# A change to a kernel

A Trainium2 kernel in Tile. Each change is traced through the code before it is run; then its result is given, and at the end why.

## The inputs

From the reference program:

~~~python
D_MODEL = 1024
BATCH = 1
SEQ = 512
DEPTH = 2
N_MIXERS = 2
N_GLA_LAYERS = (DEPTH + 1) // 2
N_SWA_LAYERS = DEPTH // 2
GLA_HEADS = 4
GLA_DK = D_MODEL // 2
GLA_DV = D_MODEL
GLA_HK = GLA_DK // GLA_HEADS
GLA_HV = GLA_DV // GLA_HEADS
GLA_GATE_RANK = 16
GLA_GATE_NORMALIZER = 16.0
GLA_CHUNK = 64
GLA_IN = 2 * GLA_DK + 2 * GLA_DV + GLA_GATE_RANK
SWA_HEAD_DIM = 64
SWA_Q_HEADS = D_MODEL // SWA_HEAD_DIM
SWA_GROUP = 8
SWA_KV_HEADS = SWA_Q_HEADS // SWA_GROUP
SWA_WINDOW = 128
SWA_BLOCK = SWA_WINDOW
SWA_IN = (SWA_Q_HEADS + 2 * SWA_KV_HEADS) * SWA_HEAD_DIM
D_FF = 4 * D_MODEL
NORM_EPS = 1e-6
POOL_WINDOWS = (2, 4, 8, 16)
POOL_GROUP = D_MODEL // 8
POOL_WIDTH = POOL_GROUP * len(POOL_WINDOWS)
SSM_D_INNER = D_MODEL
SSM_HEAD_DIM = 64
SSM_HEADS = SSM_D_INNER // SSM_HEAD_DIM
SSM_GROUPS = 2
SSM_STATE = 128
SSM_CONV = 4
SSM_CHUNK = 128
SSM_CONV_DIM = SSM_D_INNER + 2 * SSM_GROUPS * SSM_STATE
EVEN_IN = POOL_WIDTH + SSM_D_INNER + SSM_CONV_DIM + SSM_HEADS
def setup_inputs(seed=0):
    out = dict(first_inputs(seed))
    for name, value in second_inputs(seed + 1).items():
        if name != "x":
            out[name + "_2"] = value
    return out
def setup_inputs(seed=0):
    import zlib
    import numpy as np
    out = dict(_drawn_inputs(seed))
    spreads = {}
    factors = {'gla_b_gate_up': 8.0,
     'swa_sinks': 7.274,
     'pool_scale_2': 3.714,
     'conv_b_2': 8.0,
     'd_skip_2': 8.0,
     'ssm_norm_w_2': 4.522,
     'q_norm_w_2': 8.0,
     'kv_norm_w_2': 5.023,
     'fgate_b_2': 29.944}
    for name, (base, spread) in spreads.items():
        noise = np.random.default_rng([zlib.crc32(name.encode()), seed]).standard_normal(out[name].shape)
        drawn = base * np.exp(spread * noise) if base else spread * noise
        out[name] = __import__('jax').numpy.asarray(drawn.astype(out[name].dtype))
    for name, factor in factors.items():
        out[name] = (out[name] * factor).astype(out[name].dtype)
    return out
~~~

## The kernel

This version passes the check below. Parts that the changes do not touch are left out, as marked.

~~~python
import numpy as np
import concourse.bass as bass
import concourse.tile as tile
from concourse import mybir
F32 = mybir.dt.float32
BF16 = mybir.dt.bfloat16
F32R = mybir.dt.float32r
U32 = mybir.dt.uint32
AF = mybir.ActivationFunctionType
ALU = mybir.AluOpType
P, T, D, NT = 128, 512, 1024, 4
NEG = -1.0e30
ALPHA = 4.0 ** 0.25
GLA_IN, SWA_IN, EVEN_IN, ODD_IN, DFF, DFF2 = 3088, 1280, 3088, 2344, 4096, 2816
def _consts():
    parts, at = [], {}
# ... lines 17 to 19 left out
        at[name] = (sum(p.shape[1] for p in parts), a.shape[1])
        parts.append(b)
    i = np.arange(P)
    same = (i[:, None] // 64) == (i[None, :] // 64)
# ... lines 24 to 43 left out
VCOLS = {}
# ... lines 45 to 54 left out
def _cvec(x):
    out = np.zeros((P, NV), np.float32)
    def put(name, a):
        c0, k = VCOLS[name]
# ... lines 59 to 92 left out
WSHAPES = {"gla_w_in": (1, D, GLA_IN), "gla_w_out": (1, D, D), "swa_w_in": (1, D, SWA_IN), "swa_w_out": (1, D, D),
# ... lines 94 to 97 left out
class Weights:
# ... lines 99 to 107 left out
    def pack(self, x):
        out = {}
        for stream, specs in self.specs.items():
            flat = np.empty(self.size[stream], np.float32)
            o = 0
            for parts, l, rows, ku, w in specs:
                b = np.concatenate([np.asarray(x[s])[l][rows][:, c] for s, c in parts], 1)
# ... lines 115 to 117 left out
            out[stream] = flat
        return out
STREAMS = {"gla_in": ["gla_w_in"], "gla_out": ["gla_w_out"], "swa_in": ["swa_w_in"], "swa_out": ["swa_w_out"],
           "up0": ["mlp_w_up"], "up1": ["mlp_w_up"], "dn0": ["mlp_w_down"], "dn1": ["mlp_w_down"],
           "ev_in": ["even_w_in_2"], "ev_out": ["even_w_out_2"], "od_in": ["odd_w_in_2"], "uq": ["w_uq_2"],
           "ukv": ["w_ukv_2"], "od_out": ["odd_w_out_2"], "gu0": ["ffn_w_gate_2", "ffn_w_up_2"],
# ... lines 124 to 140 left out
class _Rows:
    def __init__(self, tiles):
        self.tiles = tiles
    def __getitem__(self, i):
        return self.tiles[i[1]][(i[0],) + tuple(i[2:])]
class Net:
    def __init__(self, tc, I, out, weights, stack):
        self.tc, self.nc, self.I, self.out, self.W = tc, tc.nc, I, out, weights
        pool = lambda name, bufs, **k: stack.enter_context(tc.tile_pool(name=name, bufs=bufs, **k))
        self.pw = pool("w", 1)
        self.ps = pool("ps", 4, space=bass.MemoryType.PSUM)
        self.pc = pool("c", 1)
        self.n = 0
        self.raws = ["raw", "raw", "wb", "wb"]
        nc = self.nc
        self.const = self.pc.tile([P, CONSTS.shape[1]], F32, name="const")
        self.cv = self.pc.tile([P, NV], F32, name="cv")
        self.selr = self.pc.tile([P, 16], F32R, name="selr")
        self.half = self.pc.tile([P, 8], F32, name="half")
        nc.gpsimd.memset(self.half, -0.5)
        self.x = [self.pc.tile([P, D], F32, name=f"x{t}") for t in range(NT)]
        self.ident = self.cv[:, VCOLS["ident"][0] : VCOLS["ident"][0] + P]
    def c(self, name):
        o, n = CAT[name]
        return self.const[:, o : o + n]
    def swm(self):
        o = CAT["upper"][0]
        return self.const[:, o : o + 1024].rearrange("p (a c) -> p a c", a=2)[:, :, :P]
    def cam(self, n):
        o = CAT["evm"][0]
        return self.const[:, o - n : o]
    def v(self, name, k):
        return self.cv[:, VCOLS[name][0] + k : VCOLS[name][0] + k + 1]
    def nm(self, s):
        self.n += 1
        return f"{s}_{self.n}"
    def bank(self, tag):
        return self.ps.tile([P, 512], F32, tag=tag, name=self.nm("ps" + tag), bufs=4)
    def big(self, dt=F32R):
        return self.pw.tile([P, 8, T], dt, tag="T", name=self.nm("T"), bufs=6)
    def s(self, dt=F32):
        return self.pw.tile([P, 512], dt, tag="s", name=self.nm("s"), bufs=8)
    def w(self, dt=F32):
        return self.pw.tile([P, 512], dt, tag="w", name=self.nm("w"), bufs=12)
    def sm(self, n=16, bufs=12):
        return self.pw.tile([P, 16], F32, tag="sm", name=self.nm("sm"), bufs=bufs)[:, :n]
    def junk(self):
        return self.pw.tile([P, 512], BF16, tag="junk", name=self.nm("junk"), bufs=1)
    def small(self):
        b = self.pw.tile([P, 56], F32, tag="small", name=self.nm("small"), bufs=1)
        r = BROWS.index("small")
        self.nc.gpsimd.dma_start(b, self.I["bvec"][r : r + 1, :56].to_broadcast([P, 56]))
        return b
    def bcast(self, name):
        b = self.pw.tile([P, D], F32, tag="wb", name=self.nm("wb"), bufs=2)
        r = BROWS.index(name)
        self.nc.gpsimd.dma_start(b, self.I["bvec"][r : r + 1, :].to_broadcast([P, D]))
        return b
    def split(self, hi, lo, src, scale=None, bias=None):
        nc = self.nc
        if bias is not None:
            a = nc.scalar.activation(hi, src, AF.Identity, bias=bias)
            b = nc.vector.scalar_tensor_tensor(out=lo, in0=src, scalar=bias, in1=hi.bitcast(F32), op0=ALU.add, op1=ALU.subtract)
        elif scale is not None:
            a = nc.scalar.activation(hi, src, AF.Copy, scale=scale)
            b = nc.vector.scalar_tensor_tensor(out=lo, in0=src, scalar=scale, in1=hi.bitcast(F32), op0=ALU.mult, op1=ALU.subtract)
        else:
            a = nc.scalar.copy(hi, src)
            b = nc.vector.tensor_tensor(out=lo, in0=src, in1=hi.bitcast(F32), op=ALU.subtract)
        return a, b
    def mm(self, out, a, b, first, last):
        self.nc.tensor.matmul(out, a, b, start=first, stop=last)
    def mm3(self, out, ah, al, bh, bl, first, last):
        self.mm(out, ah, bh, first, False)
        self.mm(out, ah, bl, False, False)
        self.mm(out, al, bh, False, last)
    def spare(self):
        t = self.big().rearrange("p a c -> p (a c)")
        return [(t[:, 2048 * i : 2048 * i + 1024], t[:, 2048 * i + 1024 : 2048 * i + 2048]) for i in range(2)]
    def unit(self, stream, parts, l, ks, scale=None, rowmap=None, room=None):
        nc = self.nc
        rows = np.concatenate([np.arange(k * P, (k + 1) * P) for k in ks])
        if rowmap is not None:
            rows = rowmap[rows]
        ku = len(ks)
        off, w = self.W.block(stream, parts, l, rows, ku)
        n = ku * w
        tag = self.raws.pop(0) if self.raws else "raw"
        raw = self.pw.tile([P, 1024], F32, tag=tag, name=self.nm(tag), bufs=2)[:, :n]
        nc.sync.dma_start(raw, self.I["w_" + stream][off : off + P * n].rearrange("(p c) -> p c", p=P))
        if room is None:
            room = [self.pw.tile([P, 1024], F32R, tag=x, name=self.nm(x), bufs=4) for x in ("whi", "wlo")]
        h_, l_ = room
        f = lambda q, a, b: (h_[:, q * w + a : q * w + b], l_[:, q * w + a : q * w + b])
        if scale is None:
            self.split(h_[:, :n], l_[:, :n], raw)
        else:
            for q, k in enumerate(ks):
                self.split(*f(q, 0, w), raw[:, q * w : q * w + w], scale=None if scale is None else scale(k))
        return f
    def units(self, stream, parts, l, korder, scale=None, rowmap=None):
        w = sum(len(c) for _, c in parts)
        ku = 1
        while ku * 2 * w <= 1024 and ku * 2 <= len(korder):
            ku *= 2
# ... lines 246 to 259 stand in the diff
                tok = slice(256 * th, 256 * th + 256)
                for j in range(N):
                    r = self.bank("ga"[j % 2])[: ws[j], :256]
                    for ks, f in us:
                        for q, k in enumerate(ks):
                            self.mm3(r, *f(q, o[j], o[j + 1]), hi[:, k, tok], lo[:, k, tok], k == 0, k == K - 1)
                    evac(j, r, 256 * th, 256 * th + 256)
                    if j in (1, 2):
                        xT.trace(j + 2)
            return
        bs = [self.bank(tag) for _ in tiles]
        for ks, load in us:
            f = load()
            last = ks[-1] == K - 1
            for j, q in [(j, q) for j in range(N) for q in range(len(ks))] if last else [(j, q) for q in range(len(ks)) for j in range(N)]:
                k = ks[q]
                self.mm3(bs[j][: ws[j]], *f(q, o[j], o[j + 1]), hi[:, k], lo[:, k], k == 0, k == K - 1)
                if k == K - 1:
                    evac(j, bs[j][: ws[j]], 0, T)
    def mmt(self, out, act, w, first, last):
        (ah, al), (wh, wl) = act, w
        self.mm(out, ah, wh, first, False)
        self.mm(out, ah, wl, False, False)
        self.mm(out, al, wh, False, last)
    def gemm_b(self, stream, l, parts, xT, evac, scale=None, tokens=False, K=8, tag="g"):
        hi, lo = xT
        us = self.units(stream, parts, l, list(range(K)), scale)
        w = sum(len(c) for _, c in parts)
        def one(b, t, f, q, k):
            tok = slice(t * P, t * P + P)
            self.mmt(b[:, :w], (hi[:, k, tok], lo[:, k, tok]), f(q, 0, w), k == 0, k == K - 1)
            if k == K - 1:
                evac(t, b[:, :w])
        if tokens:
            us_, us = list(us), []
            for i, (ks, load) in enumerate(us_):
                if i % 2 == 0 and i < 4:
                    xT.trace(1 + i // 2)
                us.append((ks, load()))
            xT.rest()
            for t in range(NT):
                b = self.bank("g")
                for i, (ks, f) in enumerate(us):
                    if t > 0 and i == len(us) // 2:
                        xT.trace(t + 2)
                    for q, k in enumerate(ks):
                        one(b, t, f, q, k)
            return
        bs = [self.bank(tag) for _ in range(NT)]
        for ks, load in us:
            f = load()
            last = ks[-1] == K - 1
            for t, q in [(t, q) for t in range(NT) for q in range(len(ks))] if last else [(t, q) for q in range(len(ks)) for t in range(NT)]:
                one(bs[t], t, f, q, ks[q])
    def bias_rows(self, name):
        nc = self.nc
        b = self.pw.tile([P, D], F32R, tag="wb", name=self.nm("wb"), bufs=2)
# ... lines 317 to 325 left out
    def out_gemm(self, stream, src, l, K, act, bound, scale=None, rowmap=None, order1=None, bias=None):
        banks = {}
        for half in range(2):
            order = list(range(K)) if half == 0 or order1 is None else order1
            us = list(self.units(stream, [(src, np.arange(512) + 512 * half)], l, order, scale, rowmap))
# ... lines 331 to 345 left out
            rooms = self.spare() + self.spare() if half else [None]
# ... lines 347 to 355 left out
    def rstd(self, ss, n, eps, cols=1):
        r = self.sm(cols)
        self.nc.gpsimd.tensor_scalar(out=r, in0=ss, scalar1=1.0 / n, scalar2=eps, op0=ALU.mult, op1=ALU.add)
        r2 = self.sm(cols)
        self.nc.gpsimd.tensor_tensor(out=r2, in0=r, in1=self.half[:, :cols], op=ALU.pow)
        return r2
    def sumsq2(self, a, b, both=False):
        nc = self.nc
        ss = self.sm(2)
        for i, src in enumerate((a, b)):
            if both and i == 1:
                nc.vector.tensor_tensor_reduce(out=self.w(), in0=src, in1=src, scale=1.0, scalar=0.0, op0=ALU.mult, op1=ALU.add,
                                               accum_out=ss[:, 1:2])
# ... lines 369 to 373 left out
    def to_xT(self, t, halves, xT):
        nc = self.nc
        hi, lo = xT
        tok = slice(t * P, t * P + P)
        for h in range(2):
# ... lines 379 to 383 left out
            ks = slice(4 * h, 4 * h + 4)
            self.split(hi[:, ks, tok], lo[:, ks, tok], b.rearrange("p (k c) -> p k c", k=4))
    def pre(self, t, xT, norm, both=False):
# ... lines 387 to 407 left out
    def post_ln(self, t, pa, pb, g, b):
# ... lines 409 to 415 left out
        mv = self.sm(2)
# ... lines 417 to 429 left out
        xT = None if nxt == "end" else self.new_xT()
# ... lines 431 to 436 left out
        bound.xT = xT or XT(None, None)
        return bound, xT
    def start(self, norm):
        nc = self.nc
        xT = self.new_xT()
        load = lambda t: nc.sync.dma_start(self.x[t], self.I["x"][t * P : t * P + P, :])
# ... lines 443 to 455 left out
        xT.rest = rest
        return xT
    def ffn(self, xT, kind, l, post, nxt):
        nc = self.nc
        mlp = kind == "mlp"
        K = 32 if mlp else 22
        hs = [self.big(F32) for _ in range(-(-K // 8))]
        h = lambda k: hs[k // 8][:, k % 8]
        scale = (lambda k: self.v(f"mlppre{l}", k)) if mlp else None
        col = lambda n: np.arange(n * P, n * P + P)
        for g in range(8 if mlp else 11):
            if mlp:
                tiles = [("mlp_w_up", col(4 * g + j)) for j in range(4)]
                def evac(j, b, t0, t1):
# ... lines 470 to 472 left out
            else:
                tiles = [(s, col(2 * g + j)) for s in ("ffn_w_gate_2", "ffn_w_up_2") for j in range(2)]
                def evac(j, b, t0, t1):
# ... lines 476 to 482 left out
        src, stream = ("mlp_w_down", f"dn{l}") if mlp else ("ffn_w_down_2", f"fd{l}")
        bs = {(hf, t): self.bank("ga"[hf]) for hf in range(2) for t in range(NT)}
        def one(hf, t, k, ah, al, w):
            tok = slice(t * P, t * P + P)
            self.mmt(bs[hf, t], (ah[:, tok], al[:, tok]), w, k == 0, k == K - 1)
        late, rooms = [], []
        for i in range(K // 2):
            hl = []
            for k in (2 * i, 2 * i + 1):
                hh, ll = self.w(F32R), self.w(F32R)
                self.split(hh, ll, h(k))
                hl.append((hh, ll))
            for hf in range(2):
                if i >= K // 2 - 2 and not rooms:
                    rooms = self.spare()
# ... lines 498 to 512 left out
    def gla(self, xT, post, nxt):
        nc = self.nc
        scale = lambda k: self.v("mixpre0", k)
        src = "gla_w_in"
        ar = np.arange
# ... lines 518 to 521 left out
        oT = self.new_xT()
# ... lines 523 to 549 left out
        def ev_qk(names):
            def ev(j, b, t0, t1):
                kind, h = names[j]
                if kind == "q":
                    nc.vector.scalar_tensor_tensor(out=E[h], in0=b, scalar=float(128 ** -0.5), in1=E[h], op0=ALU.mult, op1=ALU.mult)
                else:
                    nc.vector.tensor_tensor(out=Ei[h], in0=b, in1=Ei[h], op=ALU.mult)
            return ev
        def qk(names):
            tiles = [(src, ar(P) + h * P + (0 if n == "q" else 512)) for n, h in names]
            self.gemm_a("gla_in", 0, tiles, xT, ev_qk(names), scale)
        def v_half(i, tokens=False):
            def ev(t, b):
                nc.scalar.copy(vv[:, t, 512 * i : 512 * i + 512], b)
            self.gemm_b("gla_in", 0, [(src, 1024 + 512 * i + ar(512))], xT, ev, scale, tokens=tokens)
        def g_half(i):
            def ev(t, b):
                nc.scalar.activation(gg[:, t, 512 * i : 512 * i + 512], b, AF.Silu)
            self.gemm_b("gla_in", 0, [(src, 2048 + 512 * i + ar(512))], xT, ev, scale)
        def head(h):
# ... lines 570 to 588 left out
            for n in range(7):
# ... lines 590 to 592 left out
                rows = slice(64 * (n % 2), 64 * (n % 2) + 64)
# ... lines 594 to 601 left out
            at = self.w()
# ... lines 603 to 605 left out
            ss = self.sm(4)
            obs = []
            for t in range(NT):
# ... lines 609 to 612 left out
                tok = slice(t * P, t * P + P)
                self.mm(r, at[:, tok], vv[:, t, hc], True, False)
                if t > 0:
                    self.mm(r, qz[0][:, tok], Sn(2 * t), False, False)
                self.mm(r, qz[1][:, tok], Sn(2 * t + 1), False, True)
                nc.scalar.activation(self.junk()[:, :256], r, AF.Square, accum_out=ss[:, t : t + 1])
            r_ = self.rstd(ss, 256, 1e-6, 4)
            on = []
            for t in range(NT):
                if t % 2 == 0:
                    on.append(self.w())
                c = slice((t % 2) * 256, (t % 2) * 256 + 256)
                nc.vector.scalar_tensor_tensor(out=on[-1][:, c], in0=obs[t // 2][:, c], scalar=r_[:, t : t + 1], in1=gg[:, t, hc], op0=ALU.mult, op1=ALU.mult)
            for j in range(2):
                b = self.bank("a")
                for t in range(NT):
                    c0 = (t % 2) * 256 + j * P
                    nc.tensor.transpose(b[:, t * P : t * P + P], on[t // 2][:, c0 : c0 + P], self.ident)
                self.split(oT[0][:, 2 * h + j], oT[1][:, 2 * h + j], b)
# ... lines 632 to 639 left out
        self.gemm_a("gla_in", 0, [(src, 3072 + ar(16))], xT, ev_glr, scale)
# ... lines 641 to 644 left out
        head(0)
        head(1)
        qk([("q", 2), ("k", 2), ("q", 3), ("k", 3)])
        v_half(1)
        g_half(1)
        head(2)
        head(3)
        bound, xT2 = self.bounder(post, nxt)
        act = lambda k, t: (oT[0][:, k, t * P : t * P + P], oT[1][:, k, t * P : t * P + P])
        self.out_gemm("gla_out", "gla_w_out", 0, 8, act, bound, scale=lambda k: self.v("gnorm", k % 2), order1=[6, 7, 0, 1, 2, 3, 4, 5])
        return xT2
    def swa(self, xT, post, nxt):
        nc = self.nc
        scale = lambda k: self.v("mixpre1", k)
        src = "swa_w_in"
        small = self.small()
# ... lines 661 to 667 stand in the diff
                n = names[j]
                if n == "k":
                    self.split(kh[:, t0:t1], kl[:, t0:t1], b, bias=self.v("swab", 8))
                elif n == "v":
                    vT = self.w()[:, : t1 - t0]
                    nc.scalar.activation(vT, b, AF.Identity, bias=self.v("swab", 9))
# ... lines 674 to 686 stand in the diff
                bk = self.bank("a")
                p = self.s()
                ps.append(p)
                k0 = max(b - 1, 0) * P
                nk = b * P + P - k0
                for hh in range(2):
                    rows = slice(64 * hh, 64 * hh + 64)
                    r = bk[:, 256 * hh : 256 * hh + nk]
                    pr = p[:, 256 * hh : 256 * hh + nk]
                    qs = slice(b * P, b * P + P)
                    self.mm3(r, qh[rows, j, qs], ql[rows, j, qs], kh[rows, k0 : k0 + nk], kl[rows, k0 : k0 + nk], True, True)
                    i = 2 * b + hh
                    m = self.swm() if b else self.c("causal")
                    v = (lambda a: a.rearrange("p (a c) -> p a c", a=2)) if b else (lambda a: a)
                    nc.vector.tensor_tensor_reduce(out=v(pr), in0=v(r), in1=m, scale=-0.125, scalar=nsink[:, 2 * j + hh : 2 * j + hh + 1],
                                                   op0=ALU.add, op1=ALU.min, accum_out=nm[:, i : i + 1])
                    nc.scalar.activation(pr, pr, AF.Exp, scale=-1.0, bias=nm[:, i : i + 1], accum_out=den[:, i : i + 1])
            def norm():
                es = self.sm(8)
                nc.vector.tensor_tensor(out=es.rearrange("p (b h) -> p b h", h=2), in0=nm.rearrange("p (b h) -> p b h", h=2),
# ... lines 707 to 710 left out
                for b in range(4):
                    for hh in range(2):
                        i = 2 * b + hh
                        pr = ps[b][:, 256 * hh : 256 * hh + (256 if b else P)]
                        nc.vector.tensor_scalar(out=pr, in0=pr, scalar1=den[:, i : i + 1], scalar2=None, op0=ALU.mult)
            return ps, [lambda b=b: block(b) for b in range(4)] + [norm]
        def values(j, ps):
            o, pT = [], {}
            def tr(kt):
                nq = 256 if kt < 3 else P
                bk = self.bank("a")
                for hh in range(2):
                    c0 = 256 * hh
                    nc.tensor.transpose(bk[:, c0 : c0 + P], ps[kt][:, c0 + (P if kt else 0) : c0 + (P if kt else 0) + P], self.ident)
                    if kt < 3:
                        nc.tensor.transpose(bk[:, c0 + P : c0 + 256], ps[kt + 1][:, c0 : c0 + P], self.ident)
                pth, ptl = self.w(F32R), self.w(F32R)
                v = lambda a: a.rearrange("p (a c) -> p a c", a=2)[:, :, :nq]
                self.split(v(pth), v(ptl), v(bk))
                pT[kt] = pth, ptl, nq
# ... lines 731 to 748 stand in the diff
        late = []
        def pair(j):
            nonlocal late
            if j < 8:
                ps, steps = scores(j)
# ... lines 754 to 760 stand in the diff
            if j < 6:
                proj([j + 2])
        bound, xT2 = self.bounder(post, nxt)
        act = lambda k, t: (oT[0][:, k, t * P : t * P + P], oT[1][:, k, t * P : t * P + P])
        self.out_gemm("swa_out", "swa_w_out", 0, 8, act, bound, rowmap=SWA_ROWS, order1=[7, 6, 0, 1, 2, 3, 4, 5], bias=bias)
        return xT2
    def even(self, xT, post, nxt):
        nc = self.nc
        src = "even_w_in_2"
        ar = np.arange
        small = self.small()
        tm = lambda a: a.rearrange("p a c -> p (a c)").rearrange("p (t c) -> p t c", t=NT)
        h8 = lambda a: a.rearrange("p (e c) -> p e c", c=64)
        b8 = lambda a: a.unsqueeze(2).to_broadcast([P, 8, 64])
        z, xs, ub = tm(self.big(F32)), None, None
        cst = self.w(F32R)
        identr, evmr, selr = cst[:, 0:128], cst[:, 128:256], self.selr[:64]
        nc.scalar.copy(identr, self.ident)
# ... lines 779 to 782 left out
        dt, da, nacs, eacs, dst, cd, t0_, t1_ = [sc[:, 64 * i : 64 * i + 64] for i in range(8)]
        Bm, Cm, Bt, cbT, prev = {}, {}, {}, {}, {}
        def z_half(i, tokens=False):
            def ev(t, b):
                nc.scalar.activation(z[:, t, 512 * i : 512 * i + 512], b, AF.Silu)
            self.gemm_b("ev_in", 0, [(src, 512 + 512 * i + ar(512))], xT, ev, tokens=tokens)
        def ev_dt(b):
            d = self.w()
            nc.scalar.activation(d[:16], b, AF.Identity, bias=self.v("dtb", 0)[:16])
            p = self.bank("a")
            for t in range(NT):
                nc.tensor.transpose(p[:, 16 * t : 16 * t + 16], d[:16, t * P : t * P + P], self.ident[:16, :16])
# ... lines 795 to 797 left out
            nc.scalar.activation(u, u, AF.Exp, scale=-1.0)
# ... lines 799 to 832 left out
        def ev(names):
            def f(j, b, t0, t1):
                nonlocal xs, ub
                n = names[j]
                if n == "dt":
                    ev_dt(b)
                elif n[0] == "B":
                    g = int(n[1])
                    Bm[g] = self.s()
                    conv(8 + g, b, Bm[g])
                    p = self.bank("a")
                    for t in range(NT):
                        nc.tensor.transpose(p[:, t * P : t * P + P], Bm[g][:, t * P : t * P + P], self.ident)
                    Bt[g] = self.s()
                    nc.scalar.copy(Bt[g], p)
                elif n[0] == "C":
                    g = int(n[1])
                    Cm[g] = self.s()
                    conv(10 + g, b, Cm[g])
                    p = self.bank("a")
                    for t in range(NT):
                        c = slice(t * P, t * P + P)
                        self.mm(p[:, c], Bm[g][:, c], Cm[g][:, c], True, True)
                    cbT[g] = self.w()
                    nc.scalar.copy(cbT[g], p)
                elif n[0] == "x":
                    i = int(n[1])
                    if xs is None:
                        xs = tm(self.big(F32))
                    y = self.w()
                    conv(i, b, y)
                    p = self.bank("a")
                    for t in range(NT):
                        nc.tensor.transpose(p[:, t * P : t * P + P], y[:, t * P : t * P + P], self.ident)
                    nc.scalar.copy(xs[:, :, i * P : i * P + P], p.rearrange("p (t c) -> p t c", t=NT))
                else:
                    if ub is None:
                        ub = self.big(F32)
                    nc.scalar.copy(ub[:, int(n[1])], b)
            return f
        def proj(names):
            base = {"u": 0, "x": 1536, "B": 2560, "C": 2816}
            cols = lambda n: 3072 + ar(16) if n == "dt" else base[n[0]] + P * int(n[1]) + ar(P)
            self.gemm_a("ev_in", 0, [(src, cols(n)) for n in names], xT, ev(names))
        def pools():
            pw = self.w()
# ... lines 879 to 897 left out
        def decays(t, g):
            tok = slice(t * P, t * P + P)
# ... lines 900 to 922 left out
        def chunk(t, g):
            tok = slice(t * P, t * P + P)
# ... lines 925 to 952 left out
        def normed(t):
            tok = slice(t * P, t * P + P)
# ... lines 955 to 957 left out
            for g in range(2):
# ... lines 959 to 963 left out
                ks = slice(4 * g, 4 * g + 4)
# ... lines 965 to 985 left out
        def act(k, t):
            tok = slice(t * P, t * P + P)
# ... lines 988 to 990 left out
    def odd(self, xT, post, nxt):
        nc = self.nc
        src = "odd_w_in_2"
        ar = np.arange
# ... lines 995 to 1000 left out
        ckn = [self.w() for _ in range(2)]
# ... lines 1002 to 1011 left out
        def ev_c(t, b):
            tok = slice(t * P, t * P + P)
# ... lines 1014 to 1016 left out
            ss = self.sm(1)
# ... lines 1018 to 1020 left out
        def fgate():
# ... lines 1022 to 1030 left out
            for r in (0, 64):
                nc.scalar.activation(NF[r : r + 8], p[:8], AF.Copy, scale=-8.0)
# ... lines 1033 to 1036 left out
        def flush():
            nonlocal late
            _weave(order, [], late)
            late = []
        def head(q, k, v, scale, out, row, decay=None):
            nonlocal late
            ps, nm, den = [], self.sm(4), self.sm(4)
            def block(b):
                n = b * P + P
                bk = self.bank("a")[:, :n]
                if decay is not None:
                    rr = slice(row, row + 64)
                    self.mm(bk, selr[rr, decay : decay + 1].to_broadcast([64, P]), NF[rr, :n], True, False)
                self.mm3(bk, *q(b), *k(n), decay is None, True)
                p = self.s()[:, :n]
                ps.append(p)
                nc.vector.tensor_tensor_reduce(out=p, in0=bk, in1=self.cam(n), scale=-scale, scalar=3.0e38, op0=ALU.add, op1=ALU.min,
                                               accum_out=nm[:, b : b + 1])
                nc.scalar.activation(p, p, AF.Exp, scale=-1.0, bias=nm[:, b : b + 1], accum_out=den[:, b : b + 1])
            def norm():
                nc.vector.reciprocal(den, den)
                for b in range(NT):
                    nc.vector.tensor_scalar(out=ps[b], in0=ps[b], scalar1=den[:, b : b + 1], scalar2=None, op0=ALU.mult)
            _weave(order, [lambda b=b: block(b) for b in range(NT)] + [norm], late)
            late = values(ps, v, out, row)
        def values(ps, v, out, row):
            m = 64 if row == 0 else P
            pT, o = {}, []
            def tr(kt):
                n = T - kt * P
                bk = self.bank("a")[:, :n]
                for b in range(kt, NT):
                    nc.tensor.transpose(bk[:, (b - kt) * P : (b - kt) * P + P], ps[b][:, kt * P : kt * P + P], self.ident)
                ph, pl = self.w(F32R)[:, :n], self.w(F32R)[:, :n]
                self.split(ph, pl, bk)
                pT[kt] = ph, pl
            def pv(kt):
                if kt == 0:
                    o.append(self.bank("a"))
                vh, vl = v(kt)
                self.mm3(o[0][:m, kt * P :], vh, vl, *pT[kt], kt == 0, kt == NT - 1)
            end = lambda: self.split(out[0], out[1], o[0][row : row + 64])
# ... lines 1079 to 1173 stand in the diff
            tok = slice(t * P, t * P + P)
            o = oF if k < 4 else oM
            return o[:, k % 4, tok], o[:, 4 + k % 4, tok]
        self.out_gemm("od_out", "odd_w_out_2", 0, 8, act, bound, order1=[6, 7, 0, 1, 2, 3, 4, 5])
        return xT2
def _arrays(x):
    x = {k: np.asarray(v) for k, v in x.items()}
    return {"x": np.ascontiguousarray(x["x"].reshape(T, D)), "consts": CONSTS, "cvec": _cvec(x), "bvec": _bvec(x),
            "wg3": _wg3(x), "poolw": np.ascontiguousarray(x["pool_w_2"][0].transpose(1, 0, 2).reshape(P, 512))}, x
def _wsize(stream):
    n = 0
    for s in STREAMS[stream]:
        _, a, b = WSHAPES[s]
        n += a * b
    return n
def _program(net, parts):
    xT = net.start(parts[0] in ("gla", "mlp0", "swa", "mlp1"))
# ... lines 1191 to 1198 left out
    for i, p in enumerate(parts):
        n = "end" if i + 1 == len(parts) else "norm" if parts[i + 1] in ("mlp0", "swa", "mlp1") else "plain"
        xT = L[p](xT, n)
ALL = ["gla", "mlp0", "swa", "mlp1", "even", "ffn0", "odd", "ffn1"]
def kernel(**inputs):
# ... lines 1204 to 1208 left out
    I = {}
    for k, a in arrays.items():
        I[k] = nc.dram_tensor("in_" + k, a.shape, mybir.dt.from_np(a.dtype), kind="ExternalInput").ap()
    for st in STREAMS:
        I["w_" + st] = nc.dram_tensor("in_w_" + st, (_wsize(st),), F32, kind="ExternalInput").ap()
    out = nc.dram_tensor("out", (T, D), F32, kind="ExternalOutput").ap()
# ... lines 1215 to 1221 left out
~~~

## The check

Each version is built for the chip and then run in the instruction-level simulator with its race detector on. The run must end, and the outputs must be finite and agree with the reference within bounds. A version can fail by a data race, a semaphore race, a deadlock, NaN or inf, wrong values, a read of memory that it has not written, or a refusal by the build. The simulator fills memory that was never written with NaN and refuses most reads of bytes that still belong to an earlier tile. Tile gives a tile its slot at its first write; tiles of one tag take their slots in the order in which the code first writes them, while other ready work may be reordered; a deadlock over slots is found when the kernel is built.

## Change 1, to the kernel above

~~~diff
--- before.py
+++ after.py
@@ -246,14 +246,14 @@
         for i in range(0, len(korder), ku):
             ks = korder[i : i + ku]
             yield ks, lambda room=None, ks=ks: self.unit(stream, parts, l, ks, scale, rowmap, room)
-    def gemm_a(self, stream, l, tiles, xT, evac, scale=None, halves=False, K=8, tag="g"):
+    def gemm_a(self, stream, l, tiles, xT, evac, scale=None, halves=False, K=8, tag="g", rooms=()):
         hi, lo = xT
         us = self.units(stream, tiles, l, list(range(K)), scale)
         ws = [len(c) for _, c in tiles]
         o = [int(v) for v in np.cumsum([0] + ws)]
         N = len(tiles)
         if halves:
-            us = [(ks, load()) for ks, load in us]
+            us = [(ks, load(*rooms[i : i + 1])) for i, (ks, load) in enumerate(us)]
             xT.trace(2)
             xT.rest()
             for th in range(2):
@@ -661,7 +661,11 @@
         nsink = self.sm()
         nc.vector.tensor_scalar(out=nsink, in0=small[:, 0:16], scalar1=-1.0, scalar2=None, op0=ALU.mult)
         qh, ql = self.big(), self.big()
-        kh, kl, vh, vl = [self.w(F32R) for _ in range(4)]
+        kh, kl = self.w(F32R), self.w(F32R)
+        rooms = [None, None] + self.spare()
+        vz = [self.pw.tile([P, 1024], F32R, tag=x, name=self.nm(x), bufs=4) for x in ("whi", "wlo")]
+        for v in vz:
+            nc.gpsimd.memset(v.bitcast(F32), 0.0)
         oT = self.new_xT()
         def ev(names):
             def f(j, b, t0, t1):
@@ -674,13 +678,15 @@
                     p = self.bank("a")[:, : t1 - t0]
                     for c in range(0, t1 - t0, P):
                         nc.tensor.transpose(p[:, c : c + P], vT[:, c : c + P], self.ident)
-                    self.split(vh[:, t0:t1], vl[:, t0:t1], p)
+                    for hh in range(2):
+                        own = lambda a: a.rearrange("p (b c) -> p b c", c=P)[:, :, 64 * hh : 64 * hh + 64]
+                        self.split(*[own(v[:, 512 * hh + t0 : 512 * hh + t1]) for v in vz], own(p))
                 else:
                     self.split(qh[:, n, t0:t1], ql[:, n, t0:t1], b, bias=self.v("swab", n))
             return f
-        def proj(names, halves=False):
+        def proj(names, halves=False, rooms=()):
             cols = lambda n: SWA_K if n == "k" else SWA_V if n == "v" else SWA_Q[n]
-            self.gemm_a("swa_in", 0, [(src, cols(n)) for n in names], xT, ev(names), scale, halves=halves)
+            self.gemm_a("swa_in", 0, [(src, cols(n)) for n in names], xT, ev(names), scale, halves=halves, rooms=rooms)
         def scores(j):
             ps, nm, den = [], self.sm(8), self.sm(8)
             def block(b):
@@ -731,18 +737,14 @@
             def pv(kt):
                 pth, ptl, nq = pT[kt]
                 if kt == 0:
-                    o.extend(self.bank("a") for _ in range(2))
-                ks = slice(kt * P, kt * P + P)
+                    o.append(self.bank("a"))
                 for hh in range(2):
-                    r = o[hh][:, kt * P : kt * P + nq]
+                    r = o[0][:, kt * P : kt * P + nq]
+                    v = [a[:, 512 * hh + kt * P : 512 * hh + kt * P + P] for a in vz]
                     c = slice(256 * hh, 256 * hh + nq)
-                    self.mm(r, vh[:, ks], pth[:, c], kt == 0, False)
-                    self.mm(r, vh[:, ks], ptl[:, c], False, False)
-                    self.mm(r, vl[:, ks], pth[:, c], False, kt == 3)
+                    self.mm3(r, *v, pth[:, c], ptl[:, c], kt == hh == 0, kt == 3 and hh == 1)
             def end():
-                for hh in range(2):
-                    rows = slice(64 * hh, 64 * hh + 64)
-                    self.split(oT[0][rows, j], oT[1][rows, j], o[hh][rows])
+                self.split(oT[0][:, j], oT[1][:, j], o[0])
             return [lambda kt=kt: tr(kt) for kt in range(4)] + [lambda kt=kt: pv(kt) for kt in range(4)] + [end]
         S, T_, V = (lambda i: ("s", i)), (lambda i: ("v", i)), (lambda i: ("v", 4 + i))
         order = [S(0), T_(0), S(1), T_(2), V(0), S(2), T_(1), V(2), S(3), T_(3), V(1), V(3), ("v", 8), S(4)]
@@ -754,7 +756,7 @@
             _weave(order, steps if j < 8 else [], late)
             if j < 8:
                 late = values(j, ps)
-        proj(["k", "v", 0, 1], halves=True)
+        proj(["k", "v", 0, 1], halves=True, rooms=rooms)
         bias = self.bias_rows("swabo")
         for j in range(9):
             pair(j)
@@ -1079,95 +1081,121 @@
             return [lambda kt=kt: tr(kt) for kt in range(NT)] + [lambda kt=kt: pv(kt) for kt in range(NT)] + [end]
         self.gemm_b("od_in", 0, [(src, np.concatenate([2056 + ar(288), 1536 + ar(8)]))], xT, ev_c, tokens=True)
         fgate()
-        fv = self.big()
-        self.gemm_b("od_in", 0, [(src, 1024 + ar(512))], xT, lambda t, b: self.split(fv[:, t], fv[:, 4 + t], b))
-        oF = None
-        def fox_qk(g):
-            d = self.big()
-            names = [(x, 2 * g + i) for i in range(2) for x in (0, 1)]
-            def ev(j, b, t0, t1):
-                at = 4 * (j % 2) + j // 2
-                self.split(d[:, at, t0:t1], d[:, at + 2, t0:t1], b)
-            self.gemm_a("od_in", 0, [(src, 512 * x + P * i + ar(P)) for x, i in names], xT, ev)
-            return d
-        def fox(g, d):
-            for h in range(4 * g, 4 * g + 4):
-                r = 64 * (h % 2)
-                rows, i = slice(r, r + 64), h // 2
-                j = i % 2
-                vc = slice(64 * h, 64 * h + 64) if r == 0 else slice(P * i, P * i + P)
-                head(lambda b, rows=rows, j=j: (d[rows, j, b * P : b * P + P], d[rows, 2 + j, b * P : b * P + P]),
-                     lambda n, rows=rows, j=j: (d[rows, 4 + j, :n], d[rows, 6 + j, :n]),
-                     lambda t, vc=vc: (fv[:, t, vc], fv[:, 4 + t, vc]), 0.125, (oF[rows, i], oF[rows, 4 + i]), r, decay=h)
-        d0 = fox_qk(0)
-        oF = self.big()
-        fox(0, d0)
-        d1 = fox_qk(1)
-        cqs = []
-        def ev_cq(t, b):
-            ss = self.sm(1)
-            nc.scalar.activation(self.junk(), b, AF.Square, accum_out=ss)
-            r = self.rstd(ss, 512, 1e-6)
-            c = self.w()
-            nc.vector.tensor_scalar(out=c, in0=b, scalar1=r, scalar2=None, op0=ALU.mult)
-            cqs.append(c)
-        self.gemm_b("od_in", 0, [(src, 1544 + ar(512))], xT, ev_cq)
-        fox(1, d1)
-        flush()
-        cq = self.big()
-        for t in range(NT):
+        ds, fv, oF, oM = {}, None, None, None
+        def fox_qk(i):
+            if i % 2 == 0:
+                ds[i // 2] = self.big()
+            d, j = ds[i // 2], i % 2
+            def ev(x, b, t0, t1):
+                self.split(d[:, 4 * x + j, t0:t1], d[:, 4 * x + j + 2, t0:t1], b)
+            self.gemm_a("od_in", 0, [(src, 512 * x + P * i + ar(P)) for x in (0, 1)], xT, ev)
+        def fox(h):
+            nonlocal oF
+            if h == 0:
+                oF = self.big()
+            r, i = 64 * (h % 2), h // 2
+            d, rows, j = ds[i // 2], slice(r, r + 64), i % 2
+            vc = slice(64 * h, 64 * h + 64) if r == 0 else slice(P * i, P * i + P)
+            head(lambda b: (d[rows, j, b * P : b * P + P], d[rows, 2 + j, b * P : b * P + P]),
+                 lambda n: (d[rows, 4 + j, :n], d[rows, 6 + j, :n]),
+                 lambda t: (fv[:, t, vc], fv[:, 4 + t, vc]), 0.125, (oF[rows, i], oF[rows, 4 + i]), r, decay=h)
+        def fox_v():
+            nonlocal fv
+            fv = self.big()
+            self.gemm_b("od_in", 0, [(src, 1024 + ar(512))], xT, lambda t, b: self.split(fv[:, t], fv[:, 4 + t], b))
+        cqs, cq, ck, mv = None, None, None, None
+        def low_rank():
+            nonlocal cqs
+            cqs = self.big(F32)
+            def ev(t, b):
+                ss = self.sm(1)
+                nc.scalar.activation(self.junk(), b, AF.Square, accum_out=ss)
+                r = self.rstd(ss, 512, 1e-6)
+                nc.vector.tensor_scalar(out=cqs[:, t], in0=b, scalar1=r, scalar2=None, op0=ALU.mult)
+            self.gemm_b("od_in", 0, [(src, 1544 + ar(512))], xT, ev)
+        def low_rank_T():
+            nonlocal cq, ck
+            cq = self.big()
+            for t in range(NT):
+                p = self.bank("g")
+                for k in range(4):
+                    nc.tensor.transpose(p[:, k * P : k * P + P], cqs[:, t, k * P : k * P + P], self.ident)
+                tok = slice(t * P, t * P + P)
+                self.split(cq[:, 0:4, tok], cq[:, 4:8, tok], p.rearrange("p (k c) -> p k c", k=4))
+            ck = [self.w(F32R) for _ in range(4)]
+            for t in range(NT):
+                tok = slice(t * P, t * P + P)
+                p = self.bank("g")
+                for k in range(2):
+                    c0 = 256 * (t % 2) + k * P
+                    nc.tensor.transpose(p[:, k * P : k * P + P], ckn[t // 2][:, c0 : c0 + P], self.ident)
+                for k in range(2):
+                    self.split(ck[k][:, tok], ck[2 + k][:, tok], p[:, k * P : k * P + P])
+        kvn, qn = (lambda k: self.v("kvn", k)), (lambda k: self.v("qn", k))
+        ckT = lambda: (_Rows(ck[:2]), _Rows(ck[2:]))
+        def mla_v():
+            nonlocal mv
+            mv = self.big()
+            vcols = np.concatenate([128 * h + 64 + ar(64) for h in range(8)])
+            self.gemm_b("ukv", 0, [("w_ukv_2", vcols)], ckT(), lambda t, b: self.split(mv[:, t], mv[:, 4 + t], b), scale=kvn, K=2)
+        ms = {}
+        def heads_T(gr, at, y, t):
             p = self.bank("g")
-            for k in range(4):
-                nc.tensor.transpose(p[:, k * P : k * P + P], cqs[t][:, k * P : k * P + P], self.ident)
+            for i in range(4):
+                nc.tensor.transpose(p[:96, i * P : i * P + P], y[:, 96 * i : 96 * i + 96], self.ident)
             tok = slice(t * P, t * P + P)
-            self.split(cq[:, 0:4, tok], cq[:, 4:8, tok], p.rearrange("p (k c) -> p k c", k=4))
-        ck = [self.w(F32R) for _ in range(4)]
-        for t in range(NT):
-            tok = slice(t * P, t * P + P)
-            p = self.bank("g")
-            for k in range(2):
-                c0 = 256 * (t % 2) + k * P
-                nc.tensor.transpose(p[:, k * P : k * P + P], ckn[t // 2][:, c0 : c0 + P], self.ident)
-            for k in range(2):
-                self.split(ck[k][:, tok], ck[2 + k][:, tok], p[:, k * P : k * P + P])
-        mv = self.big()
-        oM = self.big()
-        ckT = lambda K: (_Rows(ck[:2]), _Rows(ck[2:]))
-        cqT = (cq[:, 0:4], cq[:, 4:8])
-        kvn, qn = (lambda k: self.v("kvn", k)), (lambda k: self.v("qn", k))
-        for gr in range(2):
-            q_, k_ = self.big(), self.big()
-            def heads_T(dst, y, t):
-                p = self.bank("g")
-                for i in range(4):
-                    nc.tensor.transpose(p[:96, i * P : i * P + P], y[:, 96 * i : 96 * i + 96], self.ident)
-                tok = slice(t * P, t * P + P)
-                self.split(dst[:96, 0:4, tok], dst[:96, 4:8, tok], p[:96].rearrange("p (k c) -> p k c", k=4))
+            for i in range(2):
+                m = ms[2 * gr + i]
+                self.split(m[:96, at : at + 2, tok], m[:96, at + 2 : at + 4, tok], p[:96, 256 * i : 256 * i + 256].rearrange("p (k c) -> p k c", k=2))
+        def mla_qk(gr):
             def ev_k(t, b):
                 y = self.w()
                 y3 = y[:, :384].rearrange("p (n c) -> p n c", n=4)
                 nc.scalar.copy(y3[:, :, :64], b.rearrange("p (n c) -> p n c", n=4))
                 nc.scalar.copy(y3[:, :, 64:], kr[:, t].unsqueeze(1).to_broadcast([P, 4, 32]))
-                heads_T(k_, y, t)
+                heads_T(gr, 4, y, t)
             def ev_q(t, b):
                 y = self.w()
                 nc.scalar.copy(y[:, :384], b)
                 rope(y[:, :384].rearrange("p (n c) -> p n c", n=4)[:, :, 64:], y[:, 384:], t, 4)
-                heads_T(q_, y, t)
+                heads_T(gr, 0, y, t)
+            for i in range(2):
+                ms[2 * gr + i] = self.big()
             kcols = np.concatenate([128 * h + ar(64) for h in range(4 * gr, 4 * gr + 4)])
-            self.gemm_b("ukv", 0, [("w_ukv_2", kcols)], ckT(2), ev_k, scale=kvn, K=2)
-            self.gemm_b("uq", 0, [("w_uq_2", 384 * gr + ar(384))], cqT, ev_q, scale=qn, K=4)
-            if gr == 0:
-                vcols = np.concatenate([128 * h + 64 + ar(64) for h in range(8)])
-                self.gemm_b("ukv", 0, [("w_ukv_2", vcols)], ckT(2), lambda t, b: self.split(mv[:, t], mv[:, 4 + t], b), scale=kvn, K=2)
-            for i in range(4):
-                h = 4 * gr + i
-                r = 64 * (h % 2)
-                rows, j = slice(r, r + 64), h // 2
-                vc = slice(64 * h, 64 * h + 64) if r == 0 else slice(P * j, P * j + P)
-                head(lambda b: (q_[:96, i, b * P : b * P + P], q_[:96, 4 + i, b * P : b * P + P]),
-                     lambda n: (k_[:96, i, :n], k_[:96, 4 + i, :n]),
-                     lambda t, vc=vc: (mv[:, t, vc], mv[:, 4 + t, vc]), float(96 ** -0.5), (oM[rows, j], oM[rows, 4 + j]), r)
+            self.gemm_b("ukv", 0, [("w_ukv_2", kcols)], ckT(), ev_k, scale=kvn, K=2)
+            self.gemm_b("uq", 0, [("w_uq_2", 384 * gr + ar(384))], (cq[:, 0:4], cq[:, 4:8]), ev_q, scale=qn, K=4)
+        def mla(h):
+            nonlocal oM
+            if h == 0:
+                oM = self.big()
+            r, j, i = 64 * (h % 2), h // 2, h % 2
+            m, rows = ms[j], slice(r, r + 64)
+            vc = slice(64 * h, 64 * h + 64) if r == 0 else slice(P * j, P * j + P)
+            head(lambda b: (m[:96, i, b * P : b * P + P], m[:96, 2 + i, b * P : b * P + P]),
+                 lambda n: (m[:96, 4 + i, :n], m[:96, 6 + i, :n]),
+                 lambda t: (mv[:, t, vc], mv[:, 4 + t, vc]), float(96 ** -0.5), (oM[rows, j], oM[rows, 4 + j]), r)
+        fox_qk(0)
+        fox(0)
+        fox_v()
+        fox(1)
+        fox_qk(1)
+        fox(2)
+        fox_qk(2)
+        fox(3)
+        fox_qk(3)
+        fox(4)
+        low_rank()
+        fox(5)
+        low_rank_T()
+        fox(6)
+        mla_v()
+        mla_qk(0)
+        fox(7)
+        mla(0)
+        mla(1)
+        mla_qk(1)
+        for h in range(2, 8):
+            mla(h)
         flush()
         bound, xT2 = self.bounder(post, nxt)
         def act(k, t):
~~~

### Trace

1. The diff in order.
   - `gemm_a` gains `rooms`; its halves path passes a room to each `load`.
   - `swa` head: `vh, vl` (tag "w") give way to `vz` (one "whi" and one "wlo" tile, memset by GpSimd). One `spare()` ("T") supplies weight rooms.
   - `ev("v")`: splits go into two half-filled blocks of `vz`.
   - `pv`/`end`: one bank "a" instead of two, with one full-height split.
   - `odd`: reordered per head. `ds`, `fv`, `cqs`, `cq`, `mv`, `ms`, `oF`, `oM` are all "T" tiles, and `cqs` moves there from "w".

2. Rooms. `proj(["k","v",0,1])` has w = 512, so `ku` = 2 and there are four units of 1024 columns. `rooms = [None, None] + self.spare()` has four entries. `load(*rooms[0:1])` is `load(None)`, which allocates whi/wlo. Units 2 and 3 get a pair of 1024-column slices. Two of each tag plus `vz` makes 3 of 4 slots. With the default `()` the call is `load()`, as before. This closes.

3. `vz` contents. For t0 = 0, t1 = 256 and hh = 1, the destination is `v[:, 512:768]` viewed as [P, 2, 128] with columns 64:128, and the source is the same columns of `p`. The last trip, t0 = 256, fills 768:1024. The other columns are never written by a split; `nc.gpsimd.memset(v.bitcast(F32), 0.0)` covers all 1024, so no NaN is read. Whether a builder check objects to an F32R operand zeroed through an F32 view is not shown by any printed line; the Trainium skill does not say.

4. `pv`. Does one bank take both heads correctly? At kt = 0, hh = 0 `start` is true over columns 0:256. hh = 1 adds to those columns; `order` puts V(2) before V(1), so kt = 2 first overwrites 256:512, whose bits were cleared, and kt = 1 adds on 128:384. The Trainium skill's PSUM page says `first_mm` clears bits over the whole 2 KiB bank and that later writes add or overwrite according to the bits. Zero columns contribute zero to the other head's rows, so `o[0]` holds both halves, and `end` splits all 128 rows. Values hold.

5. "T" in `swa`: xT (2), qh, ql and spare make five. oT (2) is first written at `end` of j = 0, when the spare's readers in the first proj are already behind it. This fits `bufs=6`.

6. `odd`, indices. `fox_qk(1)` writes `d[:, 4*x+1]` and `+2`. Heads 2 and 3 read rows of `d[.,1]`, `d[.,3]`, `d[.,5]`, `d[.,7]`, which match. Head 0's `v` lambda reads `fv` only when its values run inside `fox(1)`, after `fox_v()` has set it. For MLA, q goes to m[0:2] with lows at 2:4, and k to 4:6 with lows at 6:8, matching `mla`. Indices are right.

7. `odd`, live "T" tiles against `bufs=6`.
   - `fox_qk(0)`: xT (2), ds0 = 3. `fox_v`: 4. oF at the end of head 0 inside `fox(1)`: 5. `fox_qk(2)`: ds1 = 6.
   - `low_rank`: ds0 is free after head 3's scores; cqs makes 6.
   - `low_rank_T`: xT is free; fv, oF, ds1, cqs, cq = 5.
   - `mla_v`: cqs is free; fv, oF, ds1, cq, mv = 5.
   - `mla_qk(0)`: ms0 = 6, ms1 = 7. ds1 is still needed by `fox(7)`, which stands after it.

8. Can reordering rescue `mla_qk(0)`? ms1 needs head 7's scores to release ds1. Those use tags "a" and "s", so they may run early. How far they get depends on the odd `order`, whose definition is left out. This place therefore stays undecided; the next is taken.

9. `mla_qk(1)`. After `mla(1)`, oF, cq, mv, oM, ms0 and ms1 are live. fv goes once head 7's values have run in `mla(0)`, which lets oM in. ms0 is released after head 1's scores, and ms2 takes that slot. Live are oF, oM, mv, cq, ms1, ms2 = 6, and ms3 needs a seventh.
   - oF and oM are read by `out_gemm` at the end.
   - mv is read by values through head 7.
   - cq's last reader is the "uq" `gemm_b` in this same call.
   - ms1 is read by the scores of heads 2 and 3, later in the code.

10. Could cq be released first? In `ev_k`, each `heads_T` writes a bank "g" and splits it into ms2 and then ms3: `for i in range(2): m = ms[2 * gr + i]`. The second split cannot get a slot, so the bank stays held. Four t give four held "g" banks, which is `bufs=4`. The uq `gemm_b` needs `bs = [self.bank(tag) for _ in range(NT)]`, also "g", first written after these. It cannot start, so cq stays held.

11. Could heads 2 and 3 run ahead and free ms1? Head 2's scores fill four "s" tiles while head 1's four are still held, making 8 of 8. Head 3's scores need head 1's "s" tiles freed, hence all of head 1's `tr`. Each `tr` writes a bank "a" and then splits it into `self.w(F32R)`. Tag "w" is first written in code order, and `y = self.w()` of `ev_q`, earlier in the code, waits on the uq matmul that cannot start. The four `tr` banks therefore stay full, or an earlier `pv` bank blocks the tag sooner. Head 3 gets no bank "a", and ms1 is never released.

12. The cycle: the ms3 write waits for the release of ms1 or cq; cq waits for uq; uq waits for "g" banks held by the ms3 split. ms1 waits for head 3's scores, which wait for banks and "s" held behind "w" tiles queued after uq's `y`. No semaphore timing enters; it follows from slot counts.

13. Weighing. The `swa` half looks sound; its riskiest item is the F32 memset of an F32R operand. The `odd` half asks for seven "T" tiles twice, and the second time the holders wait on the blocked writer whatever the order. This should surface when the kernel is built, as a slot deadlock, before any value is computed.

Verdict before the run: it deadlocks (chance of passing: 10 in 100).

### Result

The version deadlocked.

~~~text
DeadlockException: Deadlock detected!
Tile wb_2918_17806 (needed by I-17807, InstDMACopy from kernel.py::197) is waiting for a slot of tag 'wb' of pool 'w' (bufs=2); all of that tag's slots are held by wb_2681_15935, wb_2682_15937.
Tile T_2391_14738 (needed by I-14767, InstTensorCopy from kernel.py::208) is waiting for a slot of tag 'T' of pool 'w' (bufs=6); all of that tag's slots are held by T_2145_13598, T_2156_13638, T_2227_14005, T_2346_14547, T_2382_14692, T_2390_14737.
Tile psg_2407_14823 (needed by I-14835, InstMatmult from kernel.py::212) is waiting for a slot of tag 'g' of pool 'ps' (bufs=4); all of that tag's slots are held by psg_2400_14760, psg_2402_14778, psg_2404_14796, psg_2406_14814.
Tile whi_2520_15320 (needed by I-15322, InstActivation from kernel.py::205) is waiting for a slot of tag 'whi' of pool 'w' (bufs=4); all of that tag's slots are held by whi_2412_14829, whi_2415_14861, whi_2502_15204, whi_2517_15288.
Tile raw_2692_15975 (needed by I-15976, InstDMACopy from kernel.py::230) is waiting for a slot of tag 'raw' of pool 'w' (bufs=2); all of that tag's slots are held by raw_2519_15318, raw_2689_15945.
If the tiles on a line above must be live at the same time, raise bufs= for their tag or give some of them another tag.
  line 1244, in kernel: with tile.TileContext(nc) as tc, ExitStack() as stack:
~~~

## Trying a fix

Step 8 left this place undecided, and step 9's came later. Counting names back from T_2391 gives ms[1] of `mla_qk(0)`. The six holders are oF (2145), fv (2156), ds[1] (2227), cq (2346), mv (2382) and ms[0] (2390). `heads_T` fills psg_2400 to psg_2406 and cannot split into ms[1], so uq's psg_2407 waits and cq stays. ds[1] waits for head 7's scores in `fox(7)`, woven with head 6's values, whose "w" tiles come after uq's `y`; likely the left-out order stops the scores there. The change put `mla_qk(0)` before `fox(7)`. `mla_qk(1)` repeats the slip: oF, oM, mv, cq, ms[1], ms[2], ms[3] make seven. The repair tried here places each call behind the last scores that read the tiles it replaces; moving calls keeps the per-head order and adds no slot.

~~~diff
--- before.py
+++ after.py
@@ -1190,10 +1190,10 @@
         fox(6)
         mla_v()
+        fox(7)
         mla_qk(0)
-        fox(7)
-        mla(0)
-        mla(1)
+        for h in range(4):
+            mla(h)
         mla_qk(1)
-        for h in range(2, 8):
+        for h in range(4, 8):
             mla(h)
         flush()
~~~

After `fox(7)`, oF, fv, cq, mv, ms[0] and ms[1] make six. fv goes with head 7's values, before oM is first written. After head 3's scores, ms[2] and ms[3] replace ms[0] and ms[1] beside oF, oM, mv and cq: six again. Every release stands earlier in the code. The "w" load is likely no higher than before, though left-out lines hold some of it. The main remaining risk is the F32 memset of `vz`, which the deadlock may have hidden. Chance of passing: 80 in 100.

The patched version passed the check.

The run confirms that the two moves remove the deadlock, and it shows no second fault; the patched version was not run on a chip. It does not test either move alone, so the one of `mla_qk(1)` is not proven necessary. The patch cures the fault and gives up `mla_qk(0)` ahead of head 7's scores and `mla_qk(1)` ahead of those of heads 2 and 3. The try's account of the left-out `order` stays a guess.

## Why change 1 failed

The rule, from the code and the message: a tag must have a slot for every tile that is live together, and a release does not help if the instructions that bring it about wait behind the blocked write. Before the change, `fox(1, d1)` and `flush()` stood ahead of `cq = self.big()`, and each `q_, k_` pair followed the scores of the group before it, so six slots were enough.

On a chip. The build stops while the instructions are being ordered, so no program exists and nothing reaches a chip.

The trace in hindsight. The outcome was right and the place wrong: step 7 counted the true fault ("ms0 = 6, ms1 = 7"), and step 8 left it "undecided" because `order` is left out.

Step 12 is false for this build: "the ms3 write waits for the release of ms1 or cq". The waiting tile is ms1. Step 9's "After `mla(1)`, oF, cq, mv, oM, ms0 and ms1 are live" describes a state that was not reached, and step 11 argues from it: ms1 never got a slot to release. Step 10's four "g" banks and cq are right, but in `mla_qk(0)`.

The squeeze at `mla_qk(1)` was never run by itself, since the patched version moves that call too. Step 3's doubt about the memset is settled as far as the check goes: the patched version keeps it and passed.

To carry over. When a reorder moves a producer ahead of the last reader of an older tile, count the live tiles of that tag at that point, and check whether the remaining readers of a tile that holds a slot, the older one or another, can run without anything queued behind the blocked write.
